# A change to a kernel

A Trainium2 kernel in Tile for eight cores. Each change is traced through the code before it is run; then its result is given, and at the end why.

## The inputs

From the reference program:

~~~python
D_MODEL = 1024
BATCH = 1
SEQ = 512
DEPTH = 2
GRID_W = 64
CTX_LEN = 256
HEAD_DIM = 64
N_GROUPS = 4
GROUP_W = D_MODEL // N_GROUPS
A_HEADS = GROUP_W // HEAD_DIM
A_KV_HEADS = A_HEADS // 2
A_WINDOW = 128
BLK = 128
CONV_CH = GROUP_W
CONV_K = 31
C_HEADS = GROUP_W // HEAD_DIM
C_QK_DIM = HEAD_DIM // 2
C_V_DIM = HEAD_DIM
D_HEADS = GROUP_W // HEAD_DIM
NA_KH = 8
NA_KW = 16
FFN_HIDDEN = -(-8 * D_MODEL // (3 * 256)) * 256
PROJ_SIZES = (A_HEADS * HEAD_DIM, A_KV_HEADS * HEAD_DIM, A_KV_HEADS * HEAD_DIM,
              2 * CONV_CH,
              C_HEADS * 2 * C_QK_DIM, C_HEADS * 2 * C_QK_DIM, C_HEADS * C_V_DIM,
              D_HEADS * HEAD_DIM, D_HEADS * HEAD_DIM, D_HEADS * HEAD_DIM)
IN_WIDTH = sum(PROJ_SIZES)
SPLIT_IDX = tuple(int(v) for v in np.cumsum(PROJ_SIZES)[:-1])
MIX_WIDTH = A_HEADS * HEAD_DIM + CONV_CH + C_HEADS * C_V_DIM + D_HEADS * HEAD_DIM
ROPE_BASE = 10000.0
EPS = 1e-6
NEG_INF = -1e30
_drawn_inputs = setup_float32
def setup_float32(seed: int = 0) -> dict:
    key = jax.random.key(0)
    ks = jax.random.split(key, 25)
    nrm = lambda k, shape, s: jax.random.normal(k, shape, jnp.float32) * s
    D, F = D_MODEL, FFN_HIDDEN
    return {
        'x': nrm(ks[0], (BATCH, SEQ, D), 1.0),
        'c': nrm(ks[1], (BATCH, D), 1.0),
        'ctx': nrm(ks[2], (BATCH, CTX_LEN, D), 1.0),
        'c_ctx': nrm(ks[3], (D,), 1.0),
        'norm1_g': 1.0 + nrm(ks[4], (DEPTH, D), 0.1),
        'norm2_g': 1.0 + nrm(ks[5], (DEPTH, D), 0.1),
        'w_ada': nrm(ks[6], (DEPTH, D, 6 * D), 0.5 * D ** -0.5),
        'b_ada': nrm(ks[7], (DEPTH, 6 * D), 0.02),
        'w_in': nrm(ks[8], (DEPTH, D, IN_WIDTH), D ** -0.5),
        'w_out': nrm(ks[9], (DEPTH, MIX_WIDTH, D), MIX_WIDTH ** -0.5),
        'attn_sink': nrm(ks[10], (DEPTH, A_HEADS), 1.0),
        'conv_w': nrm(ks[11], (DEPTH, CONV_K, 1, CONV_CH), CONV_K ** -0.5),
        'conv_b': nrm(ks[12], (DEPTH, CONV_CH), 0.02),
        'conv_ln_g': 1.0 + nrm(ks[13], (DEPTH, CONV_CH), 0.1),
        'conv_ln_b': nrm(ks[14], (DEPTH, CONV_CH), 0.02),
        'diff_lq1': nrm(ks[15], (DEPTH, C_QK_DIM), 0.1),
        'diff_lk1': nrm(ks[16], (DEPTH, C_QK_DIM), 0.1),
        'diff_lq2': nrm(ks[17], (DEPTH, C_QK_DIM), 0.1),
        'diff_lk2': nrm(ks[18], (DEPTH, C_QK_DIM), 0.1),
        'diff_subln_g': 1.0 + nrm(ks[19], (DEPTH, C_V_DIM), 0.1),
        'na_rpb': nrm(ks[20], (DEPTH, D_HEADS, 2 * NA_KH - 1, 2 * NA_KW - 1), 0.1),
        'w_gate': nrm(ks[21], (DEPTH, D, F), D ** -0.5),
        'w_up': nrm(ks[22], (DEPTH, D, F), D ** -0.5),
        'w_down': nrm(ks[23], (DEPTH, F, D), F ** -0.5),
        'final_g': 1.0 + nrm(ks[24], (D,), 0.1),
    }
def setup_float32(seed=0):
    import zlib
    import numpy as np
    out = dict(_drawn_inputs(seed))
    spreads = {}
    factors = {'norm1_g': 2.672,
     'attn_sink': 64.0,
     'conv_b': 8.0,
     'conv_ln_g': 3.744,
     'conv_ln_b': 8.0,
     'diff_lq1': 8.0,
     'diff_lk1': 8.0,
     'diff_lq2': 8.0,
     'diff_lk2': 7.139,
     'diff_subln_g': 3.607,
     'na_rpb': 8.0}
    for name, (base, spread) in spreads.items():
        noise = np.random.default_rng([zlib.crc32(name.encode()), seed]).standard_normal(out[name].shape)
        drawn = base * np.exp(spread * noise) if base else spread * noise
        out[name] = __import__('jax').numpy.asarray(drawn.astype(out[name].dtype))
    for name, factor in factors.items():
        out[name] = (out[name] * factor).astype(out[name].dtype)
    return out
def setup_inputs():
    return {k: jnp.asarray(v).astype(jnp.bfloat16) for k, v in setup_float32(0).items()}
~~~

## The kernel

This version passes the check below. Parts that the changes do not touch are left out, as marked.

~~~python
import math
from contextlib import ExitStack
import ml_dtypes
import numpy as np
import concourse.bass as bass
from concourse import mybir
BF = mybir.dt.bfloat16
F32 = mybir.dt.float32
AF = mybir.ActivationFunctionType
ALU = mybir.AluOpType
AX = mybir.AxisListType
ALLC = ("core_a", "core_b", "hbm")
# ... lines 13 to 86 left out
def kernel(tc, ins, outs):
    nc = tc.nc
    V, A, T, G, SP = nc.vector, nc.scalar, nc.tensor, nc.gpsimd, nc.sync
    C = {k: nc.inline_tensor(v, name=f"tab_{k}") for k, v in _consts().items()}
    with ExitStack() as es:
        P = es.enter_context(tc.sbuf_pool(name="persist", bufs=1))
        W = es.enter_context(tc.sbuf_pool(name="work", bufs=2))
        PB = es.enter_context(tc.psum_pool(name="psb", bufs=3))
        PQ = es.enter_context(tc.psum_pool(name="pss", bufs=2))
        def big(name, dt=F32, n=1024):
            return PB.tile([128, n], dt, name=name, tag="big")
        def small(name, dt=F32, n=512):
            return PQ.tile([128, n], dt, name=name, tag="small")
        def mm(out, lhsT, rhs, start, stop):
            T.matmul(out, lhsT=lhsT, rhs=rhs, start=start, stop=stop)
        def gate(dma, on):
            tc.add_manual_dep(
                dma.ins, on.ins.name,
                mybir.DependencyInfo(mybir.DependencyClass.Sync, mybir.DependencyReason.DATA), reason="load after",
            )
        def run(*gens):
            for g in gens:
                for _ in g:
                    pass
# ... lines 111 to 114 left out
        rpb = W.tile([64, 2, 465], BF, name="rpb", tag="snd")
# ... lines 116 to 121 left out
        def load_x(eng, c):
            src = ins["x"][0, 256 * c : 256 * c + 256] if c < 2 else ins["ctx"][0]
            return eng.dma_start(out=xr[c][:], in_=src.rearrange("(t p) f -> p t f", p=128))
        A.dma_start(out=rows[0:8, :], in_=ins["c"].rearrange("o (k p) -> (o k) p", p=128))
        A.dma_start(out=rows[8:16, :], in_=ins["c_ctx"].rearrange("(k p) -> k p", p=128))
        SP.dma_start(out=misc[:], in_=C["misc"][:])
        load_x(SP, 0)
# ... lines 129 to 142 stand in the diff
        G.dma_start(out=brow[:], in_=ins["b_ada"].rearrange("l (k p) -> (l k) p", p=128))
        G.dma_start(out=rpb[:], in_=ins["na_rpb"].rearrange("l o r c -> l (o r c)").partition_broadcast(64))
        def load_rows():
            G.dma_start(out=rows[32:48, :], in_=ins["norm2_g"].rearrange("l (k p) -> (l k) p", p=128))
            G.dma_start(out=rows[48:56, :], in_=ins["final_g"].rearrange("(k p) -> k p", p=128))
            for nm, ap in (("cb", ins["conv_b"]), ("lg", ins["conv_ln_g"]), ("lb", ins["conv_ln_b"])):
                G.dma_start(out=rows[off[nm] : off[nm] + 4, :], in_=ap.rearrange("l (k p) -> (l k) p", p=128))
        for q, nm in enumerate(("diff_lq1", "diff_lk1", "diff_lq2", "diff_lk2")):
            G.dma_start(out=lqk[:, q, :], in_=ins[nm].rearrange("l f -> (l f)").partition_broadcast(128))
        def load_small():
            for l in range(2):
                G.dma_start(out=cw31[:, 32 * l : 32 * l + 32], in_=ins["conv_w"][l, :, 0, :])
            G.dma_start(out=sink[:], in_=ins["attn_sink"].rearrange("l o -> (l o)").partition_broadcast(128))
            for l in range(2):
                G.dma_start(out=subg[64:128, l : l + 1], in_=ins["diff_subln_g"][l].rearrange("(p o) -> p o", o=1))
        h = pid >> 1
        b = nc.s_assert_within(pid & 1, min_val=0, max_val=1)
        kv = pid >> 2
# ... lines 161 to 163 left out
        cof = 32 * pid
        vof = 64 * h
        w1 = [P.tile([128, 8, 128], BF, name=f"w1_{l}") for l in range(2)]
# ... lines 167 to 169 left out
        def load_w2(l):
            src = ins["w_in"][l].rearrange("(k p) f -> p k f", p=128)
            return [
                SP.dma_start(out=w2[l][:, :, 32 * q : 32 * q + 32], in_=src[:, :, bass.ds(o + cof, 32)])
                for q, o in enumerate((1024, 1280, 512, 768))
            ]
        def load_w1(l):
            src = ins["w_in"][l].rearrange("(k p) f -> p k f", p=128)
            SP.dma_start(out=w1[l][:, :, 0:64], in_=src[:, :, bass.ds(kad, 64)])
            SP.dma_start(out=w1[l][:, :, 64:128], in_=src[:, :, bass.ds(qad, 64)])
        def load_wv(l):
            src = ins["w_in"][l].rearrange("(k p) f -> p k f", p=128)
            SP.dma_start(out=wv[l][:, :, 0:64], in_=src[:, :, bass.ds(vad, 64)])
            SP.dma_start(out=wv[l][:, :, 64:128], in_=src[:, :, bass.ds(1536 + vof, 64)])
        def load_wo(l):
            src = ins["w_out"][l]
            wo[l] = P.tile([128, 10, 1024], BF, name=f"wo_{l}", tag="wo")
            return [
                SP.dma_start(out=wo[l][:, 8:10, :], in_=src[256:512].rearrange("(t p) f -> p t f", p=128)),
                SP.dma_start(out=wo[l][0:64, 4:8, :], in_=src[768:1024].rearrange("(t p) f -> p t f", p=64)),
                SP.dma_start(out=wo[l][0:64, 0:4, :], in_=src[0:256].rearrange("(t p) f -> p t f", p=64)),
                SP.dma_start(out=wo[l][64:128, 0:4, :], in_=src[512:768].rearrange("(t p) f -> p t f", p=64)),
            ]
        def load_gu(l):
            wg[l] = P.tile([128, 8, 352], BF, name=f"wg_{l}", tag="wg")
            wu[l] = P.tile([128, 8, 352], BF, name=f"wu_{l}", tag="wu")
            SP.dma_start(out=wg[l][:], in_=ins["w_gate"][l].rearrange("(k p) f -> p k f", p=128))
            SP.dma_start(out=wu[l][:], in_=ins["w_up"][l].rearrange("(k p) f -> p k f", p=128))
        def load_wd(l):
            wd[l] = P.tile([128, 3, 1024], BF, name=f"wd_{l}", tag="wd")
            return [
                SP.dma_start(out=wd[l][:, 0:2, :], in_=ins["w_down"][l, 0:256].rearrange("(t p) f -> p t f", p=128)),
                SP.dma_start(out=wd[l][0:96, 2, :], in_=ins["w_down"][l, 256:352]),
# ... lines 203 to 207 left out
        def load_rope(n):
            r, a, z = ((64, 1024, 2048), (128, 0, 1024))[n]
            SP.dma_start(out=rope[0:r, a:z], in_=C["rope"][bass.ds(b, 1), 0:r, a:z].rearrange("o p f -> (o p) f"))
        def load_core():
            SP.dma_start(out=core[:], in_=C["core"][bass.ds(pid, 1)].rearrange("o p f -> (o p) f"))
        def load_addc():
            SP.dma_start(
                out=addc[:].rearrange("p a b c -> p (a b c)"),
                in_=C["addc"][bass.ds(b, 1)].rearrange("o p f -> (o p) f"),
            )
        def load_own():
            for c in range(3):
                src = ins["x"][0, 256 * c : 256 * c + 256] if c < 2 else ins["ctx"][0]
                SP.dma_start(out=xin[32 * c : 32 * c + 32, :], in_=src[bass.ds(cof, 32), :])
# ... lines 222 to 244 left out
        A.preload_act_table_set("natural_log_exp_and_others")
        warm = small("warm")
        for _ in range(20):
            mm(warm[:, 0:128], ones_d[:], ones_d[:], True, True)
        def spin(ps, n):
            for _ in range(n):
                mm(ps[:, 0:448], ones_d[:], misc[:, 0:448], True, True)
# ... lines 252 to 265 left out
        def rsqrt(out, in_, scale=1.0):
            p0, n = in_.start_partition(), in_.shape[0]
            A.activation(out, in_, AF.Ln, bias=epsc[p0 : p0 + n, :], scale=scale)
            A.activation(out, out, AF.Exp, scale=-0.5)
        def sigmoid(out, in_):
            p0, n = in_.start_partition(), in_.shape[0]
            q0, m = out.start_partition(), out.shape[0]
            A.activation(out, in_, AF.Relu, bias=limc[p0 : p0 + n, :])
            A.activation(out, out, AF.Exp, scale=-1.0, bias=limc[q0 : q0 + m, :])
            A.activation(out, out, AF.Ln, bias=1.0)
            A.activation(out, out, AF.Exp, scale=-1.0)
# ... lines 277 to 283 left out
        def send(key, dst, src, **kw):
            inc = cc.remote_dma_broadcast_einops(dst, src, remote_sem=sems[key], **kw)
            cc.wait_inc(sems[key], inc, acquire=[dst])
        vec = P.tile([128, 68], F32, name="vec")
        pv0 = small("pv0", BF, 1024)
# ... lines 289 to 291 left out
        scv = P.tile([128, 8, 2], BF, name="scv")
        e1 = W.tile([128, 16], F32, name="e1", bufs=1)
        mods = [P.tile([128, 48, 2], F32, name=f"mods{l}") for l in range(2)]
        gains = [P.tile([128, 2, 8, 2], F32, name=f"gains{l}") for l in range(2)]
        bada = P.tile([128, 2, 48], F32, name="bada")
        def ada(l, q, wt, copy=A.copy):
            pm = small(f"pm{l}{q}")
# ... lines 299 to 306 stand in the diff
            return done
        def ada_finish(l, q):
            a, z = ((0, 16), (16, 48))[q]
            V.tensor_tensor(
                mods[l][:, a:z, :], mr[l][q][:].rearrange("p r (j s) -> p (r j) s", s=2),
                bada[:, l, a:z].unsqueeze(2).to_broadcast([128, z - a, 2]), ALU.add,
            )
            V.scalar_tensor_tensor(
                gains[l][:, q], mods[l][:, 24 * q + 8 : 24 * q + 16, :], 1.0,
                vcol(("n1", "n2")[q], 8 * l).unsqueeze(2).to_broadcast([128, 8, 2]), ALU.add, ALU.mult,
            )
# ... lines 318 to 320 left out
        def square(c, t, act):
            o = ssq[:, 2 * c + t : 2 * c + t + 1]
            junk = W.tile([128, 1024], BF, name="junka" if act else "junkv", tag="t2k", bufs=3)
            if act:
                A.activation(junk[:], xr[c][:, t, :], AF.Square, accum_out=o)
# ... lines 326 to 341 left out
        def xpose(c, dg):
            out = []
            for n, a in ((4, 0), (2, 4), (2, 6)) if c == 1 else ((4, 0), (4, 4)):
                ps = (small if n == 2 else big)(f"px{c}{a}")
                for k in range(n):
                    for t in range(2):
                        for hl in range(2):
                            o = 256 * k + 128 * t
                            f = 128 * (a + k)
                            mm(ps[:, o : o + 128], xr[c][:, t, f : f + 128], dg[:, t, hl, :], hl == 0, hl == 1)
                out += [ps[:, 256 * k : 256 * k + 256] for k in range(n)]
            return out
        def modulate0(c, px, eng):
            s = int(c == 2)
            for k in range(4) if eng is V else range(4, 8):
                g, m = gains[0][:, 0, k, s : s + 1], mods[0][:, k, s : s + 1]
                if eng is A:
                    A.activation(H0[c][:, k, :], px[k], AF.Identity, bias=m, scale=g)
# ... lines 360 to 362 left out
        brep = W.tile([64, PITCH], BF, name="brep", tag="snd")
# ... lines 364 to 368 left out
        def bias_rows():
            for l in range(2):
                src = rpb[:, l, :]
                rev = bass.AP(src.tensor, src.offset + 464, [list(src.ap[0]), [-1, 465]])
                for w, ap in ((0, rev), (1, src)):
                    A.mul(brep[:, 48 + 465 * (2 * l + w) : 513 + 465 * (2 * l + w)], ap, colc[0:64, 1:2])
                yield
        def bias_write():
            SP.dma_start(out=bscr[:], in_=brep[:])
        def bias_read(l):
            for w in (1, 0):
                e_tab[l][w] = P.tile([128, 14, 64], BF, name=f"e{l}_{w}", tag=f"e{w}")
                for pb in range(2):
                    o = 48 + 465 * (2 * l + w) + 31 * (1 - pb) + 15
                    base = bscr[:]
                    SP.dma_start(
                        out=e_tab[l][w][64 * pb : 64 * pb + 64],
                        in_=bass.AP(base.tensor, base.offset + o, [[PITCH - 1, 64], [31, 14], [1, 64]]),
# ... lines 387 to 395 left out
        def scalars():
# ... lines 397 to 402 left out
            yield
            sm = W.tile([128, 2, 2], F32, name="lsum", bufs=1)
            V.tensor_reduce(sm[:], pr[:], axis=AX.X, op=ALU.add)
            A.activation(sm[:], sm[:], AF.Exp)
# ... lines 407 to 412 left out
            yield
        def conv_diag(l):
# ... lines 415 to 419 left out
            yield
            pw = small(f"pcw{l}")
            mm(pw[:, 0:8], wr[:], tapg[0:31], True, True)
            cwt = W.tile([128, 8], BF, name="cwt")
            A.copy(cwt[:], pw[:, 0:8])
# ... lines 425 to 428 left out
            yield
        xT = P.tile([128, 8, 96], F32, name="xT")
        def own_tokens():
            px = small("pxo", BF, 1024)
            pxv = px[:, 0:768].rearrange("p (k t) -> p k t", k=8)
            for k in range(8):
                T.transpose(pxv[:, k, :], xin[:, 128 * k : 128 * k + 128], ident[0:96, 0:96])
            V.tensor_copy(xT[:], pxv)
        def strm(c):
            return int(c == 2)
        def norm_stats(cols):
# ... lines 440 to 442 left out
            pm = small("pnorm")
            for q in range(2):
                A.activation(sq[:, 4 * q : 4 * q + 4, 0:n], xT[:, 4 * q : 4 * q + 4, a:z], AF.Square)
                for k in range(4 * q, 4 * q + 4):
                    mm(pm[:, 0:n], ones_d[:], sq[:, k, 0:n], k == 0, k == 7)
            r = W.tile([128, 96], F32, name="rn")
            rsqrt(r[:, 0:n], pm[:, 0:n])
# ... lines 450 to 454 left out
        def norm_gather(l, n, chunks, dsts, keys):
            cols = (32 * chunks[0], 32 * chunks[-1] + 32)
            xgs = [gained(gains[l][:, n, :, strm(c) : strm(c) + 1], c) for c in chunks]
            r = norm_stats(cols)
            for i, c in enumerate(chunks):
                s = strm(c)
                hs = W.tile([128, 8, 32], BF, name="hs")
                V.tensor_tensor(xgs[i][:], xgs[i][:], r[:, 32 * i : 32 * i + 32].unsqueeze(1).to_broadcast([128, 8, 32]), ALU.mult)
                V.tensor_tensor(hs[:], xgs[i][:], mods[l][:, 24 * n : 24 * n + 8, s : s + 1].to_broadcast([128, 8, 32]), ALU.add)
                send(keys[i], dsts[i][:].rearrange("p k (r t) -> p k r t", r=8), hs[:], repeat="R p k t -> S p k R t")
        def fold(ap, nch):
# ... lines 466 to 479 stand in the diff
                st["raw2"] = W.tile([128, 768], BF, name="raw2", tag="t15", bufs=7)
            raw2 = st["raw2"]
            A.copy(raw2[:, s], ps[:, 0:256])
            yield
            if c < 2:
                mm(ps[0:64, 256:512], perm2[0:64, :], raw2[0:64, s], True, True)
# ... lines 486 to 495 left out
            yield
        def glu(st, a, z):
            if "ge" not in st:
                st["ge"] = W.tile([128, 768], F32, name="ge", tag="rd", bufs=1)
            sigmoid(st["ge"][64:96, a:z], st["raw2"][96:128, a:z])
        def glu_out(nch, st):
            ge, raw2 = st["ge"], st["raw2"]
            G.tensor_tensor(rep0[0:32, 15:527], ge[64:96, 0:512], raw2[64:96, 0:512], ALU.mult)
            if nch == 3:
# ... lines 505 to 511 stand in the diff
                yield
                mm(ps[:, 256:512], perm1, raw1[:], True, True)
                ta1 = W.tile([128, 256], F32, name="ta1", tag="t1k", bufs=8)
                tb1 = W.tile([128, 256], F32, name="tb1", tag="t1k", bufs=8)
                V.tensor_tensor(ta1[:], ps[:, 0:256], rope[:, 256 * c : 256 * c + 256], ALU.mult)
# ... lines 517 to 519 left out
            else:
                A.copy(KA[0:64, s], ps[0:64, 0:256])
                if l == 0:
                    A.mul(QA[0:64, s], ps[64:128, 0:256], 0.125)
            yield
        def proj_v(l, c, H):
            ps = small(f"pv{c}")
            for t in range(2):
                for k in range(8):
                    mm(ps[:, 128 * t : 128 * t + 128], H[:, k, 128 * t : 128 * t + 128], wv[l][:, k, :], k == 0, k == 7)
            pvw = ps[:, 0:256].rearrange("p (t w f) -> p t w f", t=2, w=2)
            A.copy(VA[:, 2 * c : 2 * c + 2, 0:64], pvw[:, :, 0, :])
            A.mul(VC[:, 2 * c : 2 * c + 2, 64:128], pvw[:, :, 1, :], coef[:, l : l + 1])
        def conv_rep(l, q_ctx):
            n = 828 if q_ctx else 540
            px = big("px")
            for j in range(4):
                mm(px[32 * j : 32 * j + 32, 0:512], ident[0:32, 0:32], rep0[0:32, j : j + 512], True, True)
                mm(px[32 * j : 32 * j + 32, 512:n], ident[0:32, 0:32], rep0[0:32, 512 + j : n + j], True, True)
            A.copy(rep[:, 0:n], px[:, 0:n])
        def conv_out(l, q_ctx, nch):
            cs = W.tile([128, 8, 32 * nch], BF, name=f"cs{l}", tag="t15", bufs=7)
            for i, (a, n) in enumerate(((0, 512), (544, 256)) if q_ctx else ((0, 512),)):
                pc = small("pc")
                for g in range(8):
                    mm(pc[:, 0:n], diag[l][:, g, :], rep[:, a + 4 * g : a + 4 * g + n], g == 0, g == 7)
                V.tensor_copy(fold(cs[:], nch)[:, 2 * i : 2 * i + n // 256], pc[:, 0:n].rearrange("p (c s t) -> p c s t", s=8, t=32))
                yield
            send(f"cr{l}", cr[l][:], cs[:], rearrange="R p S f -> S p R f")
            yield
        def conv_norm(l, nt, st):
            pcv = small("pcv")
            for ct in range(2):
                for r in range(4):
                    mm(pcv[:, nt * ct : nt * ct + nt], ident, cr[l][:, 4 * ct + r, :], r == 0, r == 3)
            cx = W.tile([128, 2, nt], BF, name=f"cx{l}", bufs=1, tag="cx")
            for ct in range(2):
                V.tensor_scalar(cx[:, ct, :], pcv[:, nt * ct : nt * ct + nt], vcol("cb", 2 * l + ct, 1), None, op0=ALU.add)
            yield
            pmu = small("pmu")
            for ct in range(2):
                mm(pmu[:, 0:nt], ones_c[:], cx[:, ct, :], ct == 0, ct == 1)
            cd = W.tile([128, 2, nt], F32, name=f"cd{l}", bufs=1, tag="cd")
            V.tensor_tensor(cd[:], cx[:], pmu[:, 0:nt].unsqueeze(1).to_broadcast([128, 2, nt]), ALU.subtract)
            csq = W.tile([128, 2, nt], BF, name=f"csq{l}", bufs=1, tag="csq")
            A.activation(csq[:], cd[:], AF.Square)
            yield
            pvr = small("pvr")
            for ct in range(2):
                mm(pvr[:, 0:nt], ones_c[:], csq[:, ct, :], ct == 0, ct == 1)
            rr = W.tile([128, nt], F32, name=f"rr{l}", bufs=1, tag="rr")
            rsqrt(rr[:], pvr[:, 0:nt])
            V.tensor_tensor(cd[:], cd[:], rr[:].unsqueeze(1).to_broadcast([128, 2, nt]), ALU.mult)
            for ct in range(2):
                V.tensor_scalar(
                    cd[:, ct, :], cd[:, ct, :], vcol("lg", 2 * l + ct, 1), vcol("lb", 2 * l + ct, 1), op0=ALU.mult, op1=ALU.add
                )
            ce = W.tile([128, 2, nt], F32, name=f"ce{l}", bufs=1, tag="ce")
            sigmoid(ce[:], cd[:])
            yc = W.tile([128, 2, nt], BF, name=f"yc{l}", bufs=1, tag="yc")
            V.tensor_tensor(yc[:], cd[:], ce[:], ALU.mult)
            st["yc"] = yc
            yield
        KQ = ((KA, QA, 64), (KC, QC, 32))
        def att_max(l, which, q_ctx, st):
# ... lines 585 to 587 left out
            for t in range(4):
                ps = big("s")
                q = Q[:, 128 * t : 128 * t + 128]
                mm(ps[:, 0:512], q, K[:, 0:512], True, which == 1)
                if which == 0:
                    mm(ps[:, 0:512].rearrange("p (a f) -> p a f", a=8), ident, e_tab[l][1][:, 6 - 2 * t : 14 - 2 * t, :], False, True)
                mm(ps[:, 512:768], q, K[:, 512:768], True, True)
# ... lines 595 to 616 left out
            st["aug", which] = (V.tensor_copy if which == 0 else A.copy)(Q[d : d + w, 0 : 128 * nq], pt[d : d + w, 0 : 128 * nq])
            yield
        def att_exp(l, which, q_ctx, st):
            K, Q, d = KQ[which]
            if "PT" not in st:
                st["PT"] = [P.tile([128, 2, 2, 512], BF, name=f"PT{l}{q}", tag=f"r{q}") for q in range(3)]
            PT = st["PT"]
            for kp in range(3):
                ps = big("st")
                for u in range(2):
                    kt = 2 * kp + u
                    o = ps[:, 512 * u : 512 * u + 512]
                    bias = which == 0 and kt < 4
                    mm(o, K[:, 128 * kt : 128 * kt + 128], Q[:, 0:512], True, not bias)
                    if bias:
                        mm(o.rearrange("p (a f) -> p a f", a=8), ident, e_tab[l][0][:, 6 - 2 * kt : 14 - 2 * kt, :], False, True)
                A.activation(PT[kp][:, which].rearrange("p a f -> p (a f)"), ps[:], AF.Exp)
                yield
            PTc = None
            if q_ctx:
                PTc = W.tile([128, 2, 256], BF, name="PTc")
                ps = big("stc")
                for u in range(2):
                    mm(ps[:, 256 * u : 256 * u + 256], K[:, 512 + 128 * u : 640 + 128 * u], Q[:, 512:768], True, True)
                A.activation(PTc[:].rearrange("p a f -> p (a f)"), ps[:, 0:512], AF.Exp)
            st["P", which] = (PT, PTc)
            yield
        def att_pv(l, which, q_ctx, ys, st):
            PT = st["PT"]
            Vt = (VA, VC)[which]
            nch = 3 if q_ctx else 2
            n = 256 * nch
            po = big("po")
            for kt in range(6):
                mm(po[:, 0:512], Vt[:, kt, :], PT[kt // 2][:, which, kt % 2, :], kt == 0, which == 1 and kt == 5)
            if which == 1:
                yield
            PTc = st["P", which][1]
            if which == 0:
                mm(po[:, 0:512], selrow[64:66, :], QA[64:66, 0:512], False, True)
            if q_ctx:
                for u in range(2):
                    mm(po[:, 512:768], Vt[:, 4 + u, :], PTc[:, u, :], u == 0, which == 1 and u == 1)
                if which == 0:
                    mm(po[:, 512:768], selrow[64:66, :], QA[64:66, 512:768], False, True)
            yield
            o, d = (0, 64) if which == 0 else (64, 0)
            rd = W.tile([128, 768], F32, name="rd", tag="rd", bufs=1)
            A.activation(rd[o : o + 64, 0:n], po[d : d + 64, 0:n], AF.Ln)
            A.activation(rd[o : o + 64, 0:n], rd[o : o + 64, 0:n], AF.Exp, scale=-1.0)
            out = fold(ys[o : o + 64], nch)
            num, den = fold(po[o : o + 64], nch), fold(rd[o : o + 64], nch)
            V.tensor_tensor(out, num, den, ALU.mult)
            yield
        def subln(l, nt):
            yp = yr[l][:].rearrange("p (q u) f -> p q u f", u=2)
            oc = W.tile([128, 4, nt], F32, name=f"oc{l}", tag="t15", bufs=7)
            V.tensor_tensor(oc[64:128], yp[64:128, :, 0, :], yp[64:128, :, 1, :], ALU.add)
            oq = W.tile([128, 4, nt], BF, name=f"oq{l}", bufs=1, tag="oq")
            V.tensor_tensor(oq[64:128], oc[64:128], oc[64:128], ALU.mult)
            yield
            pn = small("pn")
            mm(pn[64:128, 0 : 4 * nt], ones_h[64:128, :], oq[64:128].rearrange("p a f -> p (a f)"), True, True)
            rh = W.tile([128, 4 * nt], F32, name=f"rh{l}", tag="t15", bufs=7)
            rsqrt(rh[64:128, :], pn[64:128, 0 : 4 * nt])
            V.scalar_tensor_tensor(
                yp[64:128, :, 0, :], oc[64:128], sg[64:128, l : l + 1],
                rh[64:128, :].rearrange("p (a f) -> p a f", a=4), ALU.mult, ALU.mult,
            )
            yield
        def out_proj(l, nt, st):
            nch = nt // 32
            pw, yc = big("pw"), st["yc"]
            g0 = 16
            for hf in range(2):
                mm(pw[:, 512 * hf : 512 * hf + 4 * nt], zeros[:], misc[:, 0 : 4 * nt], True, False)
            def part(m, ts):
                o = 512 * (m // 4) + nt * (m % 4)
                for t in ts:
                    kk = 64 if 4 <= t < 8 else 128
                    rhs = yc[:, t - 8, :] if t >= 8 else yr[l][0:kk, 2 * (t - 4) + 1, :] if t >= 4 else yr[l][:, 2 * t, :]
                    mm(pw[:, o : o + nt], wo[l][0:kk, t, 128 * m : 128 * m + 128], rhs, False, t == 9 and m % 4 == 3)
            for hf in range(2):
                for ts in ((4, 5, 6, 7), (0, 1, 2, 3), (8, 9)):
                    for m in range(4 * hf, 4 * hf + 4):
                        part(m, ts)
                pv4 = pw[:, 512 * hf : 512 * hf + 4 * nt].rearrange("p (m t) -> p m t", t=nt)
                tmp = W.tile([128, 4, 96], F32, name="rtmp", tag="t15", bufs=7)
                for a, z, s in [(0, 64, 0)] + ([(64, 96, 1)] if nt > 64 else []):
                    V.tensor_tensor(
                        tmp[:, :, a:z], pv4[:, :, a:z],
                        mods[l][:, g0 + 4 * hf : g0 + 4 * hf + 4, s : s + 1].to_broadcast([128, 4, z - a]), ALU.mult,
                    )
                xs = xT[:, 4 * hf : 4 * hf + 4, 0:nt]
                o = V.tensor_tensor(xs, xs, tmp[:, :, 0:nt], ALU.add)
                st.setdefault("res", o)
        def mixer_proj(l, c, H, st):
            if c == 0:
# ... lines 715 to 722 stand in the diff
            nt = 32 * nch
            if l:
                run(proj_c(l, 2, H[2], st))
            mc = att_max(l, 1, q_ctx, st)
            next(mc)
            next(mc)
            next(mc)
            if l == 0:
# ... lines 731 to 738 stand in the diff
            ma, ec, gc, ga = att_max(l, 0, q_ctx, st), att_exp(l, 1, q_ctx, st), att_aug(l, 1, q_ctx, st), att_aug(l, 0, q_ctx, st)
            next(gc)
            next(ma)
# ... lines 742 to 748 stand in the diff
            next(ma)
# ... lines 750 to 756 stand in the diff
            pv = att_pv(l, 1, q_ctx, ys, st)
            next(ea)
            proj_v(l, 2, H[2])
            next(ea)
            next(pv)
            next(pv)
            next(pv)
            next(ea)
# ... lines 765 to 789 stand in the diff
        def gate_up(l, c, H, own, wait=0):
            hT = W.tile([128, 3, 256], BF, name="hT", tag="t15", bufs=7)
            pg = big("pg")
            pu = small("pu")
            spin(pg, wait)
            for j, w in ((0, wg[l]), (1, wu[l])):
                for t in range(2):
                    for k in range(8):
                        o = 512 * j + 256 * t
                        mm(pg[:, o : o + 256], w[:, k, 128 * t : 128 * t + 128], H[:, k, :], k == 0, k == 7)
            for j, w in ((0, wg[l]), (1, wu[l])):
                for k in range(8):
                    mm(pu[0:96, 256 * j : 256 * j + 256], w[:, k, 256:352], H[:, k, :], k == 0, k == 7)
            yield
            first = None
            for ps, m, n, dst in ((pg, 128, 512, hT[:, 0:2, :].rearrange("p a f -> p (a f)")), (pu, 96, 256, hT[0:96, 2, :])):
                sgm = W.tile([128, 512], F32, name="sgm", tag="t2k", bufs=3)
                sigmoid(sgm[0:m, 0:n], ps[0:m, 0:n])
                o = V.tensor_tensor(sgm[0:m, 0:n], sgm[0:m, 0:n], ps[0:m, 0:n], ALU.mult)
                first = first or o
                V.tensor_tensor(dst, sgm[0:m, 0:n], ps[0:m, n : 2 * n], ALU.mult)
            own["first"] = own.get("first") or first
            own[c] = hT
            yield
        def down(l, c, hT):
            snd = W.tile([128, 8, 8, 32], BF, name="snd", tag="snd")
            for q in range(2):
                ps = big("dn")
                for m in range(4 * q, 4 * q + 4):
                    for t in range(3):
# ... lines 820 to 830 stand in the diff
            pa = small("pa")
            for r in range(8):
                mm(pa[:, 0:256], ident, rcv[l][c][:, r].rearrange("p m t -> p (m t)"), r == 0, r == 7)
            s = strm(c)
            tmp = W.tile([128, 8, 32], F32, name="ctmp", tag="t1k", bufs=8)
            V.tensor_tensor(
                tmp[:], pa[:, 0:256].rearrange("p (m t) -> p m t", m=8),
                mods[l][:, 40:48, s : s + 1].to_broadcast([128, 8, 32]), ALU.mult,
            )
            xs = xT[:, :, 32 * c : 32 * c + 32]
            return V.tensor_tensor(xs, xs, tmp[:], ALU.add)
# ... lines 842 to 846 left out
        G.tensor_tensor(
            scv[:].rearrange("p k s -> p s k"), e1[:].rearrange("p (s k) -> p s k", s=2),
            vec[:, 0:16].rearrange("p (s k) -> p s k", s=2), ALU.mult,
        )
        sent = ada(0, 0, wada0)
# ... lines 852 to 855 left out
        gate(load_x(SP, 2), sent)
# ... lines 857 to 862 left out
        pv1 = small("pv1", BF, 1024)
# ... lines 864 to 871 left out
        br = bias_rows()
        rnorm(1)
        next(br)
        next(br)
        dg = diags(1, V)
# ... lines 877 to 883 stand in the diff
        modulate0(0, px0, A)
        square(2, 0, True)
        square(2, 1, False)
        modulate0(1, px1, A)
        modulate0(1, px1, V)
        st0 = {}
        c0 = proj_c(0, 0, H0[0], st0)
        next(c0)
        rnorm(2)
        run(scal)
        dg = diags(2, V)
        a0 = proj_a(0, 0, H0[0], st0)
        next(a0)
        run(br)
        bias_write()
        bias_read(0)
# ... lines 900 to 905 stand in the diff
        next(c0)
        c1 = proj_c(0, 1, H0[1], st0)
        next(c1)
        next(a0)
        px2 = xpose(2, dg)
        next(c1)
        modulate0(2, px2, V)
        modulate0(2, px2, A)
        a1 = proj_a(0, 1, H0[1], st0)
# ... lines 915 to 917 left out
        pv2 = small("pv2", BF, 1024)
        T.transpose(pv2[:, 0:68], rows[0:68, :], ident[0:68, 0:68])
        A.copy(vec[:, 32:68], pv2[:, 32:68])
        c2 = proj_c(0, 2, H0[2], st0)
        next(c2)
        next(c2)
        st0["cd"] = conv_diag(0)
        next(st0["cd"])
        bias_add(0)
        glu(st0, 0, 512)
        mixer_send(0, H0, st0)
        bias_read(1)
        run(conv_diag(1))
        cmA.__exit__(None, None, None)
        H2 = [[P.tile([128, 8, 256], BF, name=f"H2_{l}{c}", tag=f"r{3 * l + c}") for c in range(3 - l)] for l in range(2)]
        rcv = [[P.tile([128, 8, 8, 32], BF, name=f"rcv{l}{c}", tag=f"r{5 + 3 * l + c}") for c in range(3 - l)] for l in range(2)]
        H1 = [P.tile([128, 8, 256], BF, name=f"H1_{c}", tag=f"r{10 + c}") for c in range(3)]
        names = ["mr10", "mr11", "cr1", "yc1", "ya1"]
        names += [f"h2{l}{c}" for l in range(2) for c in range(3 - l)]
        names += [f"d{l}{c}" for l in range(2) for c in range(3 - l)] + [f"h1{c}" for c in range(3)]
        cmB = tc.collective(
            replica_groups=GROUPS, sems=len(names),
            shared_outs=[mr[1][0][:], mr[1][1][:], cr[1][:], yr[1][:]] + [t[:] for t in H2[0] + H2[1] + rcv[0] + rcv[1] + H1],
# ... lines 941 to 961 stand in the diff
        next(gu)
        load_gu(1)
        down(0, 1, own[1])
        norm_gather(1, 0, [0], [H1[0]], ["h10"])
        down(0, 2, own[2])
        collect(0, 1)
# ... lines 968 to 980 stand in the diff
        run(gate_up(1, 0, H2[1][0], own, 9))
        run(gate_up(1, 1, H2[1][1], own))
        down(1, 0, own[0])
        down(1, 1, own[1])
        cmB.__exit__(None, None, None)
        og = P.tile([64, 8, 1024], BF, name="og", tag="wo")
        with tc.collective(replica_groups=GROUPS, sems=2, shared_outs=[og[:]], stream="out") as co:
            for c in range(2):
                collect(1, c)
# ... lines 990 to 993 left out
                pf = small("pf", BF, 1024)
                for k in range(8):
                    T.transpose(pf[0:32, 128 * k : 128 * k + 128], xf[:, k, :], ident)
                of = W.tile([64, 1024], BF, name="of", tag="t2k", bufs=3)
                o = slice(32 * c, 32 * c + 32)
                V.tensor_copy(of[o, :], pf[0:32, :])
                inc = co.remote_dma_broadcast_einops(og[o], of[o], remote_sem=co.sems[c], repeat="R p f -> S p R f")
                co.wait_inc(co.sems[c], inc, acquire=[og[o]])
                SP.dma_start(
# ... lines 1003 to 1005 left out
~~~

## The check

Each version is built for the chip and then run in the instruction-level simulator with its race detector on. The run must end, and the outputs must be finite and agree with the reference within bounds. A version can fail by a data race, a semaphore race, a deadlock, NaN or inf, wrong values, a read of memory that it has not written, or a refusal by the build. The simulator fills memory that was never written with NaN and refuses most reads of bytes that still belong to an earlier tile. Tile gives a tile its slot at its first write; tiles of one tag take their slots in the order in which the code first writes them, while other ready work may be reordered; a deadlock over slots is found when the kernel is built. The race detector takes semaphore waits and drains, with what follows from them, as order. Queue order serves between TensorE's matmuls and transposes, except in the row-tile case below; on another engine it does not order a compute instruction's write after an earlier compute instruction's read, whatever the distance. It also counts as data races, when nothing orders them, two engines on one PSUM bank and 32-partition quadrant, reads included; two matmuls from different row tiles of one tiling mode into one bank and quadrant; and two Pool instructions in which different Q7 cores both read or both write the same 16 partitions, the cores being counted from each operand's start partition. A wait on an engine's compute instruction covers its earlier compute instructions. Most reads of SBUF or PSUM bytes last written under another tensor's name are refused, padding included.

## Change 1, to the kernel above

~~~diff
--- before.py
+++ after.py
@@ -129,14 +129,15 @@
         pid = SP.partition_id()
         pid = SP.snap(pid, min_val=0, max_val=7)
         def load_ada(l):
-            t = P.tile([128, 8, 768], BF, name=f"wada{l}", tag="wada")
+            tags = ("wa", "wb", "wc") if l == 0 else ("r10", "r11", "r12")
+            ts = [P.tile([128, 8, 256], BF, name=f"wada{l}{q}", tag=tags[q]) for q in range(3)]
+            load_ada2(l, ts, 0)
+            return ts
+        def load_ada2(l, ts, q):
             src = ins["w_ada"][l].rearrange("(k p) f -> p k f", p=128)
-            d = SP.dma_start(out=t[:, :, 0:256], in_=src[:, :, bass.ds(256 * pid, 256)])
-            return t, d
-        def load_ada2(l, t):
-            src = ins["w_ada"][l].rearrange("(k p) f -> p k f", p=128)
-            return SP.dma_start(out=t[:, :, 256:768], in_=src[:, :, bass.ds(2048 + 512 * pid, 512)])
-        wada0, _ = load_ada(0)
+            o = 256 * pid if q == 0 else 2048 + 256 * (q - 1) + 512 * pid
+            SP.dma_start(out=ts[q][:], in_=src[:, :, bass.ds(o, 256)])
+        wada0 = load_ada(0)
         load_x(SP, 1)
         off = dict(c=0, cc=8, n1=16, n2=32, fg=48, cb=56, lg=60, lb=64)
         G.dma_start(out=rows[16:32, :], in_=ins["norm1_g"].rearrange("l (k p) -> (l k) p", p=128))
@@ -299,8 +300,8 @@
             j0, n = 2 * q, 2 + 2 * q
             for j in range(n):
                 for k in range(8):
-                    o = 128 * (j0 + j)
-                    mm(pm[:, 2 * j : 2 * j + 2], wt[:, k, o : o + 128], scv[:, k, :], k == 0, k == 7)
+                    o = 128 * ((j0 + j) % 2)
+                    mm(pm[:, 2 * j : 2 * j + 2], wt[(j0 + j) // 2][:, k, o : o + 128], scv[:, k, :], k == 0, k == 7)
             ms = W.tile([128, 8], F32, name="ms")
             done = copy(ms[:, 0 : 2 * n], pm[:, 0 : 2 * n])
             send(f"mr{l}{q}", mr[l][q][:], ms[:, 0 : 2 * n], repeat="R p f -> S p R f")
@@ -466,14 +467,14 @@
             if len(ap.shape) == 2:
                 return ap[:, 0 : 256 * nch].rearrange("p (c s t) -> p c s t", s=8, t=32)
             return ap.rearrange("p s (c t) -> p c s t", t=32)
-        def proj(w, c, H, name):
-            ps = small(name)
+        def proj(w, c, H, name, pool):
+            ps = pool(name)
             for k in range(8):
                 mm(ps[:, 0:256], w[:, k, :], H[:, k, :], k == 0, k == 7)
             return ps
         def proj_c(l, c, H, st):
             s = slice(256 * c, 256 * c + 256)
-            ps = (big if l == 0 and c == 0 else small)(f"p2{c}")
+            ps = (big if (l == 0 and c == 0) or (l == 1 and c == 0) else small)(f"p2{c}")
             for k in range(8):
                 mm(ps[:, 0:256], w2[l][:, k, :], H[:, k, :], k == 0, k == 7)
             if "raw2" not in st:
@@ -505,7 +506,7 @@
                 G.tensor_tensor(rep0[0:32, 559:815], ge[64:96, 512:768], raw2[64:96, 512:768], ALU.mult)
         def proj_a(l, c, H, st):
             s = slice(256 * c, 256 * c + 256)
-            ps = proj(w1[l], c, H, f"p1{c}")
+            ps = proj(w1[l], c, H, f"p1{c}", big if l == 1 and c == 0 else small)
             if c < 2:
                 raw1 = W.tile([128, 256], BF, name="raw1")
                 A.copy(raw1[:], ps[:, 0:256])
@@ -715,8 +716,13 @@
                 G.memset(QC[32:33, :], 0.0)
                 G.memset(QA[64:66, :], 0.0)
             gc, ga = proj_c(l, c, H[c], st), proj_a(l, c, H[c], st)
-            next(gc), next(ga), next(gc), next(ga)
+            next(gc), next(ga)
+            yield
+            next(gc), next(ga)
+            yield
+            glu(st, 256 * c, 256 * c + 256)
             proj_v(l, c, H[c])
+            yield
         def mixer_send(l, H, st):
             q_ctx = l == 0
             nch = 3 if q_ctx else 2
@@ -731,8 +737,9 @@
                 proj_v(l, 1, H[1])
             next(mc)
             next(mc)
-            glu(st, 512 if l == 0 else 0, 256 * nch)
-            glu_out(nch, st)
+            if l == 0:
+                glu(st, 512, 768)
+                glu_out(nch, st)
             run(proj_a(l, 2, H[2], st))
             if l == 0:
                 next(st["cd"])
@@ -742,7 +749,8 @@
             next(ma)
             next(gc)
             next(ma)
-            conv_rep(l, q_ctx)
+            if l == 0:
+                conv_rep(l, q_ctx)
             next(ec)
             next(ma)
             next(ec)
@@ -750,7 +758,8 @@
             next(ga)
             next(ec)
             next(ec)
-            co, ea = conv_out(l, q_ctx, nch), att_exp(l, 0, q_ctx, st)
+            cn, sn = conv_norm(l, nt, st), subln(l, nt)
+            co, ea = conv_out(l, q_ctx, nch) if l == 0 else cn, att_exp(l, 0, q_ctx, st)
             next(ga)
             next(co)
             ys = W.tile([128, 8, nt], BF, name=f"ys{l}", tag="t15", bufs=7)
@@ -765,25 +774,21 @@
             run(co)
             send(f"yc{l}", yr[l][64:128], ys[64:128], rearrange="R p S f -> S p R f")
             run(ea)
-            cn, sn = conv_norm(l, nt, st), subln(l, nt)
             pv = att_pv(l, 0, q_ctx, ys, st)
             next(pv)
             next(sn)
-            next(cn)
-            spin(small("spin"), 2)
-            next(cn)
             if l == 0:
-                ada(0, 1, wada0, V.tensor_copy)
-            else:
-                spin(small("spin"), 2)
+                next(cn)
             next(pv)
             send(f"ya{l}", yr[l][0:64], ys[0:64], rearrange="R p S f -> S p R f")
+            if l == 0:
+                next(cn)
+                ada(0, 1, wada0, V.tensor_copy)
             next(sn)
-            next(cn)
             if l == 0:
-                own_tokens()
-                ada_finish(0, 1)
-            spin(small("spin"), 7)
+                next(cn)
+            if l:
+                spin(small("spin"), 7)
             return st
         def mixer_finish(l, st):
             out_proj(l, 96 if l == 0 else 64, st)
@@ -820,11 +825,9 @@
                         kk = 128 if t < 2 else 96
                         o = 256 * (m % 4)
                         mm(ps[:, o : o + 256], wd[l][0:kk, t, 128 * m : 128 * m + 128], hT[0:kk, t, :], t == 0, t == 2)
-                f = V.tensor_copy if q == 0 else A.copy
-                f(
-                    snd[:, :, 4 * q : 4 * q + 4, :].rearrange("p s m t -> p m s t"),
-                    ps[:].rearrange("p (m s t) -> p m s t", m=4, s=8),
-                )
+                pv4 = ps[:].rearrange("p (m s t) -> p m s t", m=4, s=8)
+                for f, a in ((V.tensor_copy, 0), (A.copy, 2)):
+                    f(snd[:, :, 4 * q + a : 4 * q + a + 2, :].rearrange("p s m t -> p m s t"), pv4[:, a : a + 2])
             dst = rcv[l][c]
             send(f"d{l}{c}", dst[:].rearrange("p r m t -> p r (m t)"), snd[:].rearrange("p s m t -> p s (m t)"), rearrange="R p S f -> S p R f")
         def collect(l, c):
@@ -877,7 +880,8 @@
         px1 = xpose(1, dg)
         scal = scalars()
         next(scal)
-        load_ada2(0, wada0)
+        load_ada2(0, wada0, 1)
+        load_ada2(0, wada0, 2)
         load_own()
         ada_finish(0, 0)
         modulate0(0, px0, V)
@@ -900,6 +904,9 @@
         load_wo(0)
         load_gu(0)
         load_wd(0)
+        wada1 = load_ada(1)
+        load_ada2(1, wada1, 1)
+        load_ada2(1, wada1, 2)
         load_w2(1)
         load_w1(1)
         load_wv(1)
@@ -941,21 +948,21 @@
         )
         cc = cmB.__enter__()
         sems = dict(zip(names, cc.sems))
+        ada(1, 0, wada1, V.tensor_copy)
+        ada(1, 1, wada1, V.tensor_copy)
+        own_tokens()
+        ada_finish(0, 1)
+        spin(small("spin"), 5)
         mixer_finish(0, st0)
+        ada_finish(1, 0)
+        ada_finish(1, 1)
         norm_gather(0, 1, [0, 1, 2], H2[0], ["h200", "h201", "h202"])
         own = {}
-        wada1, d = load_ada(1)
-        gate(d, st0["res"])
-        load_ada2(1, wada1)
-        ada(1, 0, wada1)
-        ada(1, 1, wada1)
-        run(gate_up(0, 0, H2[0][0], own))
+        run(gate_up(0, 0, H2[0][0], own, 9))
         for d in load_wo(1):
             gate(d, own["first"])
         run(gate_up(0, 1, H2[0][1], own))
         down(0, 0, own[0])
-        ada_finish(1, 0)
-        ada_finish(1, 1)
         gu = gate_up(0, 2, H2[0][2], own)
         next(gu)
         collect(0, 0)
@@ -968,13 +975,19 @@
         norm_gather(1, 0, [1], [H1[1]], ["h11"])
         bias_add(1)
         st1 = {}
-        mixer_proj(1, 0, H1, st1)
-        last = collect(0, 2)
+        mp = mixer_proj(1, 0, H1, st1)
+        next(mp)
+        collect(0, 2)
+        next(mp)
+        norm_gather(1, 0, [2], [H1[2]], ["h12"])
+        next(mp)
+        run(mixer_proj(1, 1, H1, st1))
+        glu_out(2, st1)
+        conv_rep(1, False)
+        run(conv_out(1, False, 2))
+        mixer_send(1, H1, st1)
         for d in load_wd(1):
-            gate(d, last)
-        norm_gather(1, 0, [2], [H1[2]], ["h12"])
-        mixer_proj(1, 1, H1, st1)
-        mixer_send(1, H1, st1)
+            gate(d, st1["aug", 1])
         mixer_finish(1, st1)
         norm_gather(1, 1, [0, 1], H2[1], ["h210", "h211"])
         own = {}
~~~

### Trace

1. Hunks in order.
- `load_ada` makes three 4096-byte tiles (8·256·2) per layer: tags `wa`, `wb`, `wc` for layer 0 and `r10`..`r12` for layer 1. `load_ada2` loads one part.
- `ada` picks the part by `(j0 + j) // 2`.
- `proj` takes a pool; layer 1 chunk 0 of `proj_c` and `proj_a` use `big`.
- `mixer_proj` becomes a generator with three yields and does `glu` itself.
- `mixer_send`: for layer 1 the conv front end is gone and `cn` takes the place of `co`; for layer 0 `cn` moves later.
- `own_tokens` and `ada_finish(0, 1)` leave `mixer_send`.
- `down` splits its evacuation over two engines.
- `wada1` loads move before `load_w2(1)`.
- In `cmB`, `ada(1, ·)` precedes `mixer_finish(0, st0)`.
- Layer 1 is interleaved with `collect(0, 2)`, and `load_wd(1)` is gated on `st1["aug", 1]`.

2. `ada` indices. q=0: j0=0, n=2, so j=0,1 read part 0 at columns 0 and 128. q=1: j0=2, n=4: indices 2,3 read part 1, and 4,5 read part 2. Part 1 starts at 2048+512·pid, part 2 at 2304+512·pid, which is the old 512-wide range. For pid=7 part 2 ends at 2304+3584+256=6144, the width of `w_ada`. All parts are loaded before their reads. The layer 0 tags total 12288 bytes, equal to the old tile, and r10..r12 already hold 4096-byte H1 tiles.

3. Does the layer 1 reuse of r10..r12 clash with `H1`? H1 is listed in `shared_outs` of `cmB`, and `ada(1, 0, wada1, ...)` reads wada1 after `cmB.__enter__()`. Two questions follow: can a peer write H1 over unread weights, and can the slot wait close a cycle?
 - Peer write: it comes from `norm_gather(1, 0, ...)`, which reads `gains[1]` and `mods[1]`. These come from `ada_finish(1, ·)`, which reads `mr[1][0]` and `mr[1][1]`, with every rank's contribution awaited. A rank sends its part only after copying `pm`, after the matmuls that read wada1. Every H1 write therefore follows all ranks' reads of all three parts.
 - Cycle: suppose the entry claims H1's slots at once. It then needs wada1 released, which needs the `ada(1, ·)` matmuls. Those need `scv`, the loads and two `small` slots, and none of these needs the entry. `pm` is freed by `V.tensor_copy` into `ms`, whose two slots were last used by ms for (0,0) and (0,1), sent in `cmA`. The sends need the entry, but the matmuls do not need the sends. On the printed lines there is no cycle. How the entry is scheduled against the other engines is not printed.

4. Earlier holders of r10..r12, if there are any, are left out. The wada1 DMAs might wait on SP for them. The visible SP items for layer 0 (`bias_write`, `bias_read(0)`, `load_wo(0)`, `load_gu(0)`, `load_wd(0)`) precede them in the code; after them come layer 1 weights and `bias_read(1)`. No printed layer 0 consumer needs a later SP load.

5. `ada_finish(0, 1)` now runs after `cmA.__exit__`. `ada(0, 1, ...)` sends and waits on `mr01` inside cmA, with `acquire=[dst]`. `out_proj` likewise takes `yr[0]` after the exit, so data outlives the exit. Its user `mods[0][:, 16:...]` in `out_proj` comes after it; `gains[0][:, 1]` is used later still. `own_tokens` writes xT before `mixer_finish` adds into it. The tag of xin is left out.

6. Generator trips. `mp`: the first `next` does memsets, the first part of gc and ga, then yields; the second does the second parts; the third does `glu(st, 0, 256)` and `proj_v`. Three `next(mp)` calls cover all of it. `run(mixer_proj(1, 1, ...))` does columns 256..511. Without the calls nothing would execute, but both call sites iterate. `glu_out(2, st1)` then reads ge[64:96, 0:512], fully written, and raw2[64:96, 0:512], written by the two `A.copy` calls.

7. Slots around `mp`. p20 and p10 hold two of three `big` slots across `collect(0, 2)`, which takes only `small`. Chunk 1's p21 and p11 hold both `small` slots, and their second parts release them before `proj_v` asks for one. `norm_gather(1, 0, [2], ...)` takes `pnorm` in `small` while only the big pair can be open. The one-buffer tag `rd`: layer 0's rd, then ge1, then layer 1's rd; ge1's last reader is `glu_out`, written before `mixer_send`. No starvation.

8. Conv of layer 1. `conv_rep(1, False)`: n=540; `rep0` is read up to column 542; 15..526 are new, and 527..558 lie between the two written ranges as before. `conv_out` reads rep up to 28+512=540. `run(conv_out(1, False, 2))` sends `cr1` before any `conv_norm(1, ...)`. In `mixer_send`, `next(co)` does the first part of `cn` and `run(co)` the rest, so `st["yc"]` is set before `out_proj`. Every rank sends cr1 before it waits, so the PE stall on `cr[1]` ends.

9. Layer 0: `next(cn)` occurs three times, matching conv_norm's three yields; `next(sn)` occurs twice in both layers, matching subln's two. The third `next(cn)` sets `yc`. Its tiles are the same, only later.

10. `down` split: is there a PSUM bank conflict? `ps` has 1024 fp32, two banks. Blocks m=0,1 occupy columns 0..511, bank 0, read by Vector; m=2,3 occupy bank 1, read by Scalar. The Trainium skill's PSUM page makes a collision a matter of one bank and quadrant, reads included; here the banks differ. Next q uses another tile. Shapes on both sides are [128, 2, 8, 32], and the snd pieces are disjoint. The four copies cover m=0..7 before `send`.

11. Gate: `st["aug", which]` is set by the `A.copy` in att_aug for which=1, inside `mixer_send`, before the gating loop. That copy depends on nothing in `wd[1]`. wd_0's last reader is `down(0, 2, own[2])`, earlier. The removed gate on `st0["res"]` only delayed loads; DMA completion is still tracked for `ada(1, ·)`.

12. `gate_up(..., own, 9)` spins into pg, then real matmuls restart at k == 0 in each region; on one queue the order holds. `spin(small("spin"), 5)` has no reader. Pool's memsets on QC and QA write partitions 32 and 64..65, glu_out writes 0..31, so these share no write group with each other.

13. Weighing: no printed line yields a fault. The riskiest access is `ada(1, ·)` reading wada1 in r10..r12 after `cmB` was entered with H1 among its outputs; it is closed by `ada_finish(1, 0)` and `ada_finish(1, 1)` standing ahead of every H1 send, with the matmuls independent of the entry. If that reuse fails, a slot deadlock at the build would be the likely form. The forecast is a pass.

Verdict before the run: it passes the check (chance of passing: 75 in 100).

### Result

The version passed the check.

## Why change 1 passed

A near version deadlocked:

~~~text
concourse.bass_interp.DeadlockException: Deadlock detected!
Tile pa_1689 (needed by I-1690, InstMatmult from kernel.py::101) is waiting for a slot of tag 'small' of pool 'pss' (bufs=2); all of that tag's slots are held by p10_1678, p20_1667.
If the tiles on a line above must be live at the same time, raise bufs= for their tag or give some of them another tag.
Core 0, ins I-1691, InstMatmult from kernel.py::101 deadlocked waiting for instruction I-1690, InstMatmult from kernel.py::101 to start in instruction I-1691
Core 0, ins I-1692, InstMatmult from kernel.py::101 deadlocked waiting for instruction I-1691, InstMatmult from kernel.py::101 to start in instruction I-1692
[cut]
~~~

From that version to this one:

~~~diff
--- before.py
+++ after.py
@@ -468,6 +468,6 @@
                 return ap[:, 0 : 256 * nch].rearrange("p (c s t) -> p c s t", s=8, t=32)
             return ap.rearrange("p s (c t) -> p c s t", t=32)
-        def proj(w, c, H, name):
-            ps = small(name)
+        def proj(w, c, H, name, pool):
+            ps = pool(name)
             for k in range(8):
                 mm(ps[:, 0:256], w[:, k, :], H[:, k, :], k == 0, k == 7)
@@ -475,5 +475,5 @@
         def proj_c(l, c, H, st):
             s = slice(256 * c, 256 * c + 256)
-            ps = (big if l == 0 and c == 0 else small)(f"p2{c}")
+            ps = (big if (l == 0 and c == 0) or (l == 1 and c == 0) else small)(f"p2{c}")
             for k in range(8):
                 mm(ps[:, 0:256], w2[l][:, k, :], H[:, k, :], k == 0, k == 7)
@@ -507,5 +507,5 @@
         def proj_a(l, c, H, st):
             s = slice(256 * c, 256 * c + 256)
-            ps = proj(w1[l], c, H, f"p1{c}")
+            ps = proj(w1[l], c, H, f"p1{c}", big if l == 1 and c == 0 else small)
             if c < 2:
                 raw1 = W.tile([128, 256], BF, name="raw1")
~~~

The easiest place to break is the new interleaving in layer 1. `next(mp)` issues the first parts of `proj_c` and `proj_a` for chunk 0, and the generators stop with their PSUM tiles still to be used: the rotation matmul into `ps[:, 256:512]` comes only at the second `next(mp)`. Between the two stands `collect(0, 2)`, which asks for `pa = small("pa")`.

Pool `pss` has `bufs=2`. In the near version both projections took `small`, so the message lists the holders `p10_1678` and `p20_1667`, with `pa_1689` waiting. The instructions that would release the holders are written after `pa`: the rotation matmul and the Vector reads of the second parts. For `p10` the printed lines close the circle. Its reads write `ta1` and `tb1` of tag `t1k`, and `collect` writes `ctmp` of that tag earlier in the code, from `pa`. Tiles of one tag are first written in code order, so the wait never ends; the build finds this and no program results. The matching lines for `p20` are left out.

Two lines prevent it here: `(l == 0 and c == 0) or (l == 1 and c == 0)` in `proj_c`, and `big if l == 1 and c == 0 else small` in `proj_a`. The open pair now holds two of the three `big` slots, and both `small` slots remain for `pa`, and later for `pnorm` and `proj_v`. Chunk 1 still takes `small` for both, but `run(mixer_proj(1, 1, H1, st1))` puts no other `small` request between its two parts. The rule comes from the message and from Tile's slot order.

On a chip. No chip run of this version is shown, and a pass in the simulator leaves that open.

The trace in hindsight. The forecast was right, and step 7 decided it: p20 and p10 in two of three `big` slots, `collect(0, 2)` needing only `small`. It named the very place that the near version's message shows.

Step 11 stands: the printed line picks `A.copy` only for which=1, and nothing in it reads `wd[1]`. Step 8's highest read, 28+512=540, agrees with n=540.

Two steps are wrong in a part, though not in their outcome. Step 5 says that `ada(0, 1, ...)` waits inside cmA: as called here, `wait_inc` only declares the count and itself holds no engine, and the reader, `ada_finish(0, 1)`, waits for the count after the exit. Step 3 lets the H1 sends depend on both `mr[1][0]` and `mr[1][1]`, but `norm_gather(1, 0, ...)` reads only `gains[1][:, 0]` and `mods[1][:, 0:8]`, which come from `ada_finish(1, 0)` and `mr[1][0]`. Parts 1 and 2 are covered another way: each H1 send follows a `collect(0, c)`, which needs every rank's `down(0, c)` and so its `pu`, and `pu` gets a `small` slot only after `pm11` has been released.

Step 12 on Pool partitions rests on printed operands only. Steps 3 and 4 rested partly on left-out lines: how the collective's entry is scheduled, and who, if anyone, held r10 to r12. The pass settles both doubts for this build. Step 13 ranked the r10 to r12 reuse as riskiest; the evidence points to `small` instead.

To carry over. When a straight-line helper becomes a generator that pauses with PSUM tiles open, count the slots of each tag held at the pause against what the code written between the pauses requests from that same tag.
